# A change to a kernel

A Trainium2 kernel in raw Bass. Each change is traced through the code before it is run; then its result is given, and at the end why.

## The inputs

From the reference program:

~~~python
D_MODEL = 1024
BATCH = 1
SEQ = 2048
DEPTH = 2
DEC_BATCH = 8
DEC_SEQ = 16
PAST_LEN = 128
CHUNK = 64
N_PAST_CHUNKS = 8
PAST_BAND = N_PAST_CHUNKS * CHUNK
BAND = (N_PAST_CHUNKS + 1) * CHUNK
MIX_WIDTH = 3 * D_MODEL // 4
X_WIDTH = D_MODEL // 4
D_INNER = MIX_WIDTH + X_WIDTH
HD_A = 64
H_A = MIX_WIDTH // HD_A
REL_CLIP = 128
DK_B = 128
DV_B = 128
H_B = MIX_WIDTH // DK_B
H_X = 4
HD_X = X_WIDTH // H_X
N_MEM = 256
N_MIXERS = 2
N_A = (DEPTH + 1) // 2
N_B = DEPTH // 2
D_PROJ = 3 * MIX_WIDTH + X_WIDTH + D_INNER
EPS = 1e-6
NEG = -1e30
F32 = jnp.float32
kernel_name = 'hybrid_streaming_encoder_step'
_drawn_inputs = setup_inputs
def setup_inputs(seed: int = 0) -> dict:
    key = jax.random.key(seed)
    ks = jax.random.split(key, 18)
    band_len = min(PAST_BAND, PAST_LEN)
    def nrm(k, shape, s=1.0):
        return s * jax.random.normal(k, shape, F32)
    return {
        'x_prompt': nrm(ks[0], (BATCH, SEQ, D_MODEL)),
        'x_sample': nrm(ks[1], (DEC_BATCH, DEC_SEQ, D_MODEL)),
        'cache_a_k': nrm(ks[2], (N_A, DEC_BATCH, band_len, H_A, HD_A)),
        'cache_a_v': nrm(ks[3], (N_A, DEC_BATCH, band_len, H_A, HD_A)),
        'state_b': nrm(ks[4], (N_B, DEC_BATCH, H_B, DK_B, DV_B), 0.3),
        'cache_mem_k': nrm(ks[5], (DEPTH, DEC_BATCH, N_MEM, H_X, HD_X)),
        'cache_mem_v': nrm(ks[6], (DEPTH, DEC_BATCH, N_MEM, H_X, HD_X)),
        'mem_prompt': nrm(ks[7], (BATCH, N_MEM, D_MODEL)),
        'ln_g': 1.0 + nrm(ks[8], (DEPTH, D_MODEL), 0.02),
        'w_in': nrm(ks[9], (DEPTH, D_MODEL, D_PROJ), D_MODEL ** -0.5),
        'w_out': nrm(ks[10], (DEPTH, D_INNER, D_MODEL), D_INNER ** -0.5),
        'rel_bias_table': nrm(ks[11], (N_A, H_A, 2 * REL_CLIP + 1), 0.5),
        'lower_bounds': nrm(ks[12], (N_B, MIX_WIDTH)),
        'hgrn_norm_g': 1.0 + nrm(ks[13], (N_B, MIX_WIDTH), 0.02),
        'mem_norm_g': 1.0 + nrm(ks[14], (DEPTH, D_MODEL), 0.02),
        'w_mem_kv': nrm(ks[15], (DEPTH, D_MODEL, 2 * X_WIDTH), D_MODEL ** -0.5),
        'final_g': 1.0 + nrm(ks[16], (D_MODEL,), 0.02),
    }
def setup_inputs(seed=0):
    import zlib
    import numpy as np
    out = dict(_drawn_inputs(seed))
    spreads = {}
    factors = {'hgrn_norm_g': 6.024, 'mem_norm_g': 2.773, 'final_g': 2.858}
    for name, (base, spread) in spreads.items():
        noise = np.random.default_rng([zlib.crc32(name.encode()), seed]).standard_normal(out[name].shape)
        drawn = base * np.exp(spread * noise) if base else spread * noise
        out[name] = __import__('jax').numpy.asarray(drawn.astype(out[name].dtype))
    for name, factor in factors.items():
        out[name] = (out[name] * factor).astype(out[name].dtype)
    return out
~~~

## The kernel

This version passes the check below. Parts that the changes do not touch are left out, as marked.

~~~python
from contextlib import ExitStack
import concourse.bass as bass
from concourse import mybir
F32 = mybir.dt.float32
F32R = mybir.dt.float32r
U32 = mybir.dt.uint32
ALU = mybir.AluOpType
ACT = mybir.ActivationFunctionType
AX_X = mybir.AxisListType.X
P = 128
D = 1024
KD = D // P
# ... lines 13 to 17 left out
MIX = 768
MG = MIX // P
HA, HD = 12, 64
HX = 4
NMEM = 256
# ... lines 23 to 25 left out
BAND = 640
# ... lines 27 to 52 left out
def wait(eng, sem, value):
    if not (isinstance(value, int) and value <= 0):
        eng.wait_ge(sem, value)
# ... lines 56 to 67 left out
class Semaphores:
# ... lines 69 to 72 left out
    def __call__(self, name):
        self.held.append(self.ctx.enter_context(self.nc.semaphore(name)))
        return self.held[-1]
    def software(self, name):
        return self._software.enter_context(self.nc.semaphore(name))
# ... lines 78 to 87 left out
        first = [n for n in numbers if n - 1 not in numbers]
# ... lines 89 to 94 left out
        for out, src in self.loads:
            sp.dma_start(out, src).then_inc(self.sem, 16)
    def wait(self, eng):
        eng.wait_ge(self.sem, 16 * len(self.loads))
# ... lines 99 to 109 left out
class Early:
    COUNT, TILES = 5, [TS, 0, 1, 2, 3]
# ... lines 112 to 114 left out
        self.first = Ahead(sem, "pj1_first0")
        self.first.buf = sb_far("pj1_wraw0", [P, KD, 2 * P])
        self.first.loads = [(self.first.buf[:], w_in[1].rearrange("(k p) (c n) -> c p k n", p=P, n=2 * P)[ORDER[0]])]
# ... lines 118 to 141 left out
class Opening:
    RING = 5
# ... lines 144 to 150 left out
        self.vring = sb("pb_v", [P, self.RING, MIX])
        self.raw = [sb(f"pb_raw{i}", [P, KD, P])[:] for i in range(2)]
        self.q = sb("pb_q0", [P, MG, P])
        self.xq = sb("pb_xq0", [P, 2, P])
# ... lines 155 to 171 left out
        for part, at in ((half, 511), (new, 639)):
# ... lines 173 to 181 left out
        for at, to, src, done in ((0, self.raw[0], part(mk, 0, 0), self.s_raw[0]), (1, self.raw[1], part(mk, 0, 1), self.s_raw[0]),
                                  (2, self.vspare[:, 0], part(mv, 0, 0), self.s_val[0]),
                                  (3, self.vspare[:, 1], part(mv, 0, 1), self.s_val[0]),
                                  (4, self.late[0], part(mk, 1, 0), self.s_raw[1]), (5, self.late[1], part(mk, 1, 1), self.s_raw[1]),
                                  (6, self.vspare[:, 2], part(mv, 1, 0), self.s_val[1]),
                                  (7, self.q[:], cols(GQ, MG), self.s_ldq), (8, self.xq[:], cols(GX, 2), self.s_ldq),
# ... lines 188 to 196 left out
        self.ins = sb("sm_in", [P, 4, MIX])
# ... lines 198 to 200 left out
        self.xq = sb("sm_xq", [P, 2, P])
# ... lines 202 to 219 left out
    def step(self, nc, dve, i):
        m, two = 1 << (i - 1), self.two
        if i == 1:
            dve.wait_ge(self.s_q1, 1)
        else:
            dve.wait_ge(self.s_st, i - 1)
            dve.wait_ge(self.s_ca, i - 1)
        n = MIX // (2 * m)
        tot = two(self.tm[m], 1)
        nc.vector.tensor_tensor(two(self.qm[2 * m], m)[:, :, 1], two(self.qm[m], m)[:, :, 1],
                                tot[:, :, 0].to_broadcast([P, n, m]), ALU.mult)
        nc.vector.tensor_tensor(two(self.km[2 * m], m)[:, :, 0], two(self.km[m], m)[:, :, 0],
                                tot[:, :, 1].to_broadcast([P, n, m]), ALU.mult)
        nc.vector.tensor_tensor(self.tm[2 * m].unsqueeze(2), tot[:, :, 0], tot[:, :, 1], ALU.mult).then_inc(self.s_st, 1)
    def carry(self, nc, act, i):
        m, two = 1 << (i - 1), self.two
# ... lines 236 to 242 left out
class Halves:
# ... lines 244 to 251 left out
    def slot(self, i, sb, shadowed):
# ... lines 253 to 292 left out
class Terms:
# ... lines 294 to 296 left out
    ON_DVE, ON_POOL = (0, 1, 3), (5, 6)
# ... lines 298 to 301 left out
        self.raw, self.first = [], []
# ... lines 303 to 340 left out
    def add(self, nc, eng, step):
# ... lines 342 to 347 left out
        on, done = (nc.vector, self.s_dve) if j in self.ON_DVE else (nc.gpsimd, self.s_pool)
# ... lines 349 to 370 left out
        elif j in self.PLAIN:
# ... lines 372 to 399 left out
def hybrid_encoder(nc, x_prompt, x_sample, cache_a_k, cache_a_v, state_b, cache_mem_k, cache_mem_v, mem_prompt,
# ... lines 401 to 404 left out
    with top, nc.allow_non_contiguous_dma(reason="channel vectors onto partitions, and the small bias table"):
        def dram(name, shape):
            return nc.dram_tensor(name, shape, F32, kind="Internal").ap()
        def sb_in(ctx):
            return lambda name, shape, dt=F32: ctx.enter_context(nc.sbuf_tensor(name, shape, dt))
        def sb_far_in(ctx):
            return lambda name, shape, dt=F32: ctx.enter_context(nc.sbuf_tensor(name, shape, dt, side="right"))
        def ps_in(ctx):
            return lambda name, shape, dt=F32: ctx.enter_context(nc.psum_tensor(name, shape, dt))
# ... lines 414 to 507 left out
def begin(nc, sem, sb_in, ps_in, v, x, w, x_of, keep):
# ... lines 509 to 511 left out
    RING, PIECES, PER = 5, 8, 2
# ... lines 513 to 530 left out
        at = max(0, 2 * (s - 1))
# ... lines 532 to 535 left out
    with ExitStack() as ctx:
        sb, ps = sb_in(ctx), ps_in(ctx)
# ... lines 538 to 545 left out
        TP = [[ps(f"bg_tp{i}{h}", [P, 512]) for h in range(2)] for i in range(2)]
        KV = [ps(f"bg_kv{i}", [P, 512]) for i in range(4)]
        with nc.Block() as block:
            @block.sync
            def _(sp):
                def load(s):
                    if s >= RING:
                        sp.wait_ge(s_tp, 2 * (s - RING) + 2)
                    if is_mem(s):
                        t = mem_rows(s)
                        src = v["mem_prompt"][0, t * P:(t + 1) * P]
                    else:
                        src = x_of(order[s])
# ... lines 559 to 775 left out
def project(nc, l, sem, ps_in, v, x, w, x_of, proj, keep, room, early, samp, opening):
    ident, g_ln, neg_half = v["ident"], v["g_ln"], v["neg_half"]
    ALL, TILES = PASSES * STEPS, 4 * (PASSES - 1)
# ... lines 779 to 793 left out
        at = (i - 1) % 2 * P + (SHALF if i < 3 else 0)
# ... lines 795 to 815 left out
    with ExitStack() as ctx:
        ps = ps_in(ctx)
# ... lines 818 to 831 left out
        TP = ps(f"pj{l}_tp", [P, 512])
        SPACE = [B76[:, 0], B76[:, 1], B1[:], B52[:, 1], B4[:], B52[:, 0], TP[:], B3[:]]
        BANK = [B1[:], B52[:, 1], B4[:], B52[:, 0], B3[:], B76[:, 1], B76[:, 0]]
# ... lines 835 to 853 left out
        with nc.Block() as block:
# ... lines 855 to 972 left out
            def _(act):
                def copy(step):
                    q, j = divmod(step, TERMS)
                    n = x.width(q // WPAIRS)
                    act.wait_ge(s_mm, step + 1)
                    if j == 0:
                        if q >= NOUT:
                            act.wait_ge(s_st[q % NOUT], stored(q - NOUT))
                        nc.scalar.copy(halves(q, 0, 0, "both"), twice(BANK[0][:, 0:n], n)).then_inc(s_cp, 1)
                    else:
                        row, h = (1, 0) if j == 1 else (0, 1)
                        nc.scalar.copy(half(q, row, h), BANK[j][:, 0:n]).then_inc(s_cp, 1)
# ... lines 985 to 1060 left out
            def _(dve):
                def combine(step):
# ... lines 1063 to 1065 left out
                    if j == 2:
                        dve.wait_ge(s_cp, 3 * q + 2)
                        to, what, op = halves(q, 0, 0, "down"), twice(BANK[2][:, 0:n], n), ALU.add
                    if j == 3:
                        dve.wait_ge(s_cp, 3 * q + 3)
                        dve.wait_ge(s_cb, 4 * q + 1)
                        to, what, op = halves(q, 0, 0, "both"), B52[:, :, 0:n], ALU.subtract
                    if j == 4:
                        dve.wait_ge(s_cb, 4 * q + 2)
                        to, what, op = halves(q, 0, 1, "down"), twice(BANK[4][:, 0:n], n), ALU.add
                    if j == 6:
                        dve.wait_ge(s_cb, 4 * q + 3)
                        to, what, op = halves(q, 0, 0, "both"), B76[:, :, 0:n], ALU.add
# ... lines 1079 to 1247 left out
        self.xq = sb("hg_xq", [P, 2, P])
# ... lines 1249 to 1259 left out
        for buf, src in ((self.q, self.cols(proj, GQ, MG, t)), (self.f, self.cols(proj, GK, MG, t)), (self.k, self.cols(kgate, 0, MG, t))):
# ... lines 1261 to 1265 left out
def sample_mix(nc, sem, sb_in, sb_far_in, ps_in, v, o_s, woh, wol, wor, samp, ahead):
# ... lines 1267 to 1275 left out
    s_ti, s_ia, s_tk, s_ka, s_kt, s_ke = (sem(f"sm_{n}") for n in ("ti", "ia", "tk", "ka", "kt", "ke"))
    s_sc, s_mn, s_exp, s_xt, s_xp, s_pv = (sem(f"sm_{n}") for n in ("sc", "mn", "exp", "xt", "xp", "pv"))
    s_qz, s_kz, s_o, s_kv, s_dec, s_new = (sem(f"sm_{n}") for n in ("qz", "kz", "o", "kv", "dec", "new"))
    s_sq, s_ms, s_rs, s_rx, s_wh, s_wl, s_wlp = (sem(f"sm_{n}") for n in ("sq", "ms", "rs", "rx", "wh", "wl", "wlp"))
    with ExitStack() as ctx:
        sb, ps = sb_in(ctx), ps_in(ctx)
# ... lines 1282 to 1286 left out
        raw, xq = samp.raw, samp.xq
# ... lines 1288 to 1296 left out
        mn, tot, rx = (sb(f"sm_{n}", [P, HX]) for n in ("mn", "tot", "rx"))
        qz = [sb(f"sm_qz{i}", [P, SB * P]) for i in range(2)]
        seen = sb("sm_se", [P, HX, 512])
        se = [seen[:, u] for u in range(HX)]
# ... lines 1301 to 1304 left out
        X = [XA[:, 512 * i:512 * (i + 1)] for i in range(4)]
        TP = [ps(f"sm_TP{i}", [P, 512]) for i in range(2)]
# ... lines 1307 to 1317 left out
        with nc.Block() as block:
# ... lines 1319 to 1376 left out
            def _(pe):
# ... lines 1378 to 1391 left out
                def six(src, s_done):
                    for c in range(2):
                        for h, hs, at in heads_of(c):
                            ins = nc.tensor.transpose(TP[c][:, at], src[:, hs], ident[:])
                    ins.then_inc(s_done, 1)
# ... lines 1397 to 1408 left out
                def scores(u):
                    if u == 0:
                        pe.wait_ge(s_lx, 16)
                        pe.wait_ge(s_ke, SB)
                        pe.wait_ge(s_cp, 2 * (LEVELS - 1))
                    if u == 2:
                        pe.wait_ge(s_cp, 2 * LEVELS)
                    g, po = u // 2, HD * (u % 2)
                    for qd in range(QUADS):
                        rows = slice(QR * qd, QR * (qd + 1))
                        ins = nc.tensor.matmul(score_bank(u)[rows, :], xq[po:po + HD, g, rows],
                                               kT[qd // 2][po:po + HD, g, 512 * (qd % 2):512 * (qd % 2 + 1)], start=True, stop=True)
                    ins.then_inc(s_sc, 1)
# ... lines 1422 to 1502 left out
            def _(dve):
# ... lines 1504 to 1559 left out
                for h in range(MG):
                    if h + 2 < MG:
                        spread_queries(h + 2)
                    if h == MG - 1:
                        dve.wait_ge(s_sq, MG)
                        nc.vector.tensor_scalar(ms[:], ssq[:], 1.0 / P, EPS, ALU.mult, ALU.add).then_inc(s_ms, 1)
                        dve.wait_ge(s_exp, HX)
# ... lines 1567 to 1583 left out
            def _(act):
                def keys_copy(b):
                    act.wait_ge(s_kt, b + 1)
                    nc.scalar.copy(kT[b // 4][:, :, 2 * P * (b % 4):2 * P * (b % 4 + 1)], TP[b % 2][:].rearrange("p (g n) -> p g n", g=2)).then_inc(s_ke, 1)
                def six_copy(dst, s_turned, s_done):
                    act.wait_ge(s_turned, 1)
                    for c in range(2):
                        nc.scalar.copy(dst[:, 384 * c:384 * c + 384], TP[c][:, 0:384]).then_inc(s_done, 1)
                def exp(u):
                    act.wait_ge(s_mn, u + 1)
                    nc.scalar.activation(se[u][:], se[u][:], ACT.Exp, bias=mn[:, u:u + 1], scale=-1.0,
                                         accum_out=tot[:, u:u + 1]).then_inc(s_exp, 1)
                def probs(u):
                    act.wait_ge(s_xt, u + 1)
                    nc.scalar.copy(pt[u][:], TP[u % 2][:]).then_inc(s_xp, 1)
# ... lines 1599 to 1609 left out
                def weights_high(r):
                    k = ROWS[r]
                    act.wait_ge(s_lw[r], 16)
                    act.wait_ge(s_sc, HX)
# ... lines 1614 to 1638 left out
def prompt_band(nc, l, sem, sb_in, sb_far_in, ps_in, v, early, opening):
    ident, proj, mem_kT, mem_v, seqmask = (v[n] for n in ("ident", "proj", "mem_kT", "mem_v", "seqmask"))
    PAIRS, RING, LOW = KD, Opening.RING, 3
    TILES = NT + 1
    U_ALL = TILES * PAIRS
# ... lines 1644 to 1646 left out
    s_sc, s_min, s_exp, s_rs, s_tp, s_eva, s_evd, s_pv, s_gr = (
        sem(f"pb_{n}") for n in ("sc", "min", "exp", "rs", "tp", "eva", "evd", "pv", "gr"))
    s_tv, s_va, s_vd, s_y, s_yh, s_yl, s_op, s_xadd, s_bias, s_rb = (
        sem(f"pb_{n}") for n in ("tv", "va", "vd", "y", "yh", "yl", "op", "xadd", "bias", "rb"))
    s_kt, s_kea, s_ked, s_tk, s_tka, s_tkd, s_off, s_wl, s_wh = (
        sem(f"pb_{n}") for n in ("kt", "kea", "ked", "tk", "tka", "tkd", "off", "wl", "wh"))
    s_ldk, s_ldx = ([sem(f"pb_{n}{i}") for i in range(2)] for n in ("ldk", "ldx"))
    s_ldq, s_ldv, s_ldg = ([first, sem(f"pb_{n}1")] for n, first in (("ldq", opening.s_ldq), ("ldv", opening.s_ldv), ("ldg", opening.s_ldg)))
    s_raw = opening.s_raw + [sem(f"pb_raw{i}") for i in range(3, PAIRS)]
    s_val = opening.s_val + [sem(f"pb_val{i}") for i in range(3, PAIRS)]
# ... lines 1657 to 1661 left out
    with ExitStack() as ctx:
        sb, ps = sb_in(ctx), ps_in(ctx)
# ... lines 1664 to 1676 left out
        kring = sb("pb_k", [P, MG, RING * P])
        sb("pb_held", [P, opening.HELD])
        vring, tT = opening.vring, opening.vT
        q = [opening.q, sb("pb_q1", [P, MG, P])]
        xq = [opening.xq, sb("pb_xq1", [P, 2, P])]
        gt = [opening.gate, sb("pb_gate1", [P, KD, P])]
        xt = [sb(f"pb_x{i}", [P, D]) for i in range(2)]
        se = [[sb(f"pb_se{i}{h}", [P, BAND]) for h in range(2)] for i in range(2)]
        pt = [[sb(f"pb_pt{i}{h}", [P, BAND + (P if h else 8)]) for h in range(2)] for i in range(2)]
        mn = sb("pb_mn", [P, 4])
# ... lines 1687 to 1690 left out
        rb = [sb(f"pb_rb{i}", [P, P]) for i in range(2)]
        yh = [sb("pb_yh0", [P, KD, P], F32R), yh1]
# ... lines 1693 to 1700 stand in the diff
        kspare = kring[:, 4:6, P:RING * P].rearrange("p g (b n) -> p g b n", n=P)
        own, late = opening.raw, opening.late
        offs = xt[1][:, 0:512]
        KEYS = [own, late, [opening.k2], [own[0]], [late[0]], [vspare[:, 0]], [own[0]], [late[0]]]
        VALS = [[vspare[:, 0], vspare[:, 1]], [vspare[:, 2], kspare], [opening.v2], [own[1]], [late[1]], [vspare[:, 1]],
                [vspare[:, 2]], [own[1]]]
        TURN = [OP[:], SC[0][:, 512:1024], SC[1][:, 512:1024]]
        def turned_half(p):
            at = P + p % 2 * 2 * P
            return slice(at, at + 2 * P)
        def keys_of(p, qd):
            if p == 0:
                return kring[:, qd, P:RING * P]
            return wspare[:, qd] if p == 1 else kring[:, qd, turned_half(p)]
# ... lines 1715 to 1718 left out
        def is_cross(T, p):
            return T > 0 and p >= MG
        def group_of(T, p):
            return p if T else (p - XP) % KD
        def tiles_of(T, p):
            if T == 0:
                return 4 if p < XP else 3
            return min(T, RING) if p < MG else NMEM // P
        def low_of(n):
            return min(LOW, (n + 1) // 2)
        def step(u):
            return divmod(u, PAIRS)
# ... lines 1731 to 1734 left out
        def rounds_before(p):
            return sum(rounds(i) for i in range(p))
# ... lines 1737 to 1747 stand in the diff
        with nc.Block() as block:
            @block.sync
            def _(sp):
# ... lines 1751 to 1753 left out
                def load_queries(T):
                    sp.dma_start(q[T % 2][:], cols(GQ, MG, T)).then_inc(s_ldq[T % 2], 16)
                    sp.dma_start(xq[T % 2][:], cols(GX, 2, T)).then_inc(s_ldq[T % 2], 16)
                def load_keys(T):
                    slot = T % RING
                    sp.dma_start(kring[:, :, slot * P:(slot + 1) * P], cols(GK, MG, T)).then_inc(s_ldk[T % 2], 16)
                def load_values(T):
                    wait(sp, s_tv, T)
                    sp.dma_start(tT[:], cols(GV, MG, T)).then_inc(s_ldv[T % 2], 16)
# ... lines 1763 to 1768 left out
                def cached(bufs, src, g, s_in):
# ... lines 1770 to 1789 left out
                def store_values(T):
                    sp.wait_ge(s_va, T + 1)
                    sp.wait_ge(s_vd, T + 1)
# ... lines 1793 to 1797 left out
                    sp.dma_start(out, vring[:, T % RING]).then_inc(s_vo, 16)
# ... lines 1799 to 1827 left out
                sp.wait_ge(s_sc, 2 * (PAIRS - 1))
# ... lines 1829 to 1837 left out
                for T in range(2, TILES):
                    sp.wait_ge(s_sc, 2 * PAIRS * (T - 1))
                    load_queries(T)
                    load_values(T)
                    if T > RING:
                        sp.wait_ge(s_sc, 2 * (PAIRS * (T - 1) + MG))
                    load_keys(T)
                    if T == 2:
                        sp.wait_ge(s_min, 2 * PAIRS)
# ... lines 1847 to 1851 left out
                sp.wait_ge(s_min, 2 * (PAIRS * NT + MG))
# ... lines 1853 to 1867 left out
            def _(pool):
# ... lines 1869 to 1871 left out
                def spread(u):
# ... lines 1873 to 1875 left out
                    nc.gpsimd.tensor_copy(rb[u % 2][:].rearrange("p (h n) -> p h n", n=HD),
                                          rs[:, at:at + 2].unsqueeze(2).to_broadcast([P, 2, HD])).then_inc(s_rb, 1)
                for u in range(U_ALL):
# ... lines 1879 to 1883 left out
                    pool.wait_ge(s_evd, 2 * u + 2)
# ... lines 1885 to 1901 left out
            def _(pe):
                def keys_turn(p, r):
# ... lines 1904 to 1908 left out
                    for i in range(4):
                        j = 4 * r + i
                        src = KEYS[p][j // 8][:, j % 8]
                        ins = nc.tensor.transpose(TURN[n % 3][:, i * P:(i + 1) * P], src, ident[:])
                    ins.then_inc(s_kt, 1)
                def scores_sample(u, p):
                    done = rounds_before(p + 1)
                    pe.wait_ge(s_kea, (done + 1) // 2)
                    pe.wait_ge(s_ked, done // 2)
                    wait(pe, s_min, 2 * u)
                    for qd in range(QUADS):
                        rows = slice(QR * qd, QR * (qd + 1))
                        for h in range(2):
                            po = HD * h
                            if p < XP:
                                ins = nc.tensor.matmul(SC[h][rows, 0:512], xq[0][po:po + HD, p, rows], keys_of(p, qd)[po:po + HD],
                                                       start=True, stop=True)
                                if qd == QUADS - 1:
                                    ins.then_inc(s_sc, 1)
                            else:
                                nc.tensor.matmul(SC[h][rows, 0:2 * P], q[0][po:po + HD, p - XP, rows], keys_of(p, qd)[po:po + HD],
                                                 start=True, stop=True)
                    if p >= XP:
                        if p == XP:
                            pe.wait_ge(s_ldk[0], 16)
                        for h in range(2):
                            po = HD * h
                            nc.tensor.matmul(SC[h][:, 2 * P:3 * P], q[0][po:po + HD, p - XP], kring[po:po + HD, p - XP, 0:P],
                                             start=True, stop=True).then_inc(s_sc, 1)
                def scores(u):
                    T, p = step(u)
                    if p == 0:
                        pe.wait_ge(s_ldq[T % 2], 32 * (T // 2 + 1))
                        if T:
                            pe.wait_ge(s_ldk[T % 2], 16 * (T // 2 + 1))
# ... lines 1944 to 1979 stand in the diff
                    low = low_of(n)
# ... lines 1981 to 1994 stand in the diff
                    if T == 0 and p == MG + 1 and h == 0:
                        pe.wait_ge(s_va, 2)
                        pe.wait_ge(s_vd, 2)
                    for i in range(n):
# ... lines 1999 to 2004 stand in the diff
                def values_sample(p):
                    pt_of = pt[p % 2]
                    slot = p % 4 * P
                    pe.wait_ge(s_val[p], 16 * (len(VALS[p]) + (1 if p == 1 else 0)))
                    if p >= XP:
                        for h in range(2):
                            c = (p - XP) * P + h * HD
                            nc.tensor.matmul(OB[HD * h:HD * h + HD, slot:slot + P], vring[:, 0, c:c + HD], pt_of[h][:, 2 * P:3 * P],
                                             start=True, stop=False)
                    n = 4 if p < XP else 2
                    for qd in range(QUADS):
                        at = qd * QR
                        for i in range(n):
                            if p < XP:
                                j = (2 * qd + i // 2) * 2 + i % 2
                                if p == 1 and j >= 8:
                                    src = kspare[:, (j - 8) // 4, (j - 8) % 4]
                                else:
                                    src = VALS[p][j // 8][:, j % 8]
                            else:
                                src = VALS[p][0][:, 2 * qd + i]
                            for h in range(2):
                                ins = nc.tensor.matmul(OB[HD * h:HD * h + HD, slot + at:slot + at + QR], src[:, h * HD:(h + 1) * HD],
# ... lines 2028 to 2031 left out
                def values(u):
                    T, p = step(u)
                    n = tiles_of(T, p)
                    pe.wait_ge(s_eva, 2 * u + 2)
                    pe.wait_ge(s_evd, 2 * u + 2)
# ... lines 2037 to 2041 left out
                    slot = slice(p % 4 * P, (p % 4 + 1) * P)
                    for i in range(n):
                        for h in range(2):
                            rows = slice(HD * h, HD * h + HD)
                            if is_cross(T, p):
                                c = 2 * (p - MG) + h
                                val = mem_v[:, l, i, c * HD:(c + 1) * HD]
                            else:
                                val = vring[:, (T + 1 - n + i) % RING, (2 * p + h) * HD:(2 * p + h + 1) * HD]
# ... lines 2051 to 2057 stand in the diff
                    return ins
                def turn_values(T):
# ... lines 2060 to 2066 stand in the diff
                        pe.wait_ge(s_ldk[0], 16)
                        pe.wait_ge(s_va, 1)
                        pe.wait_ge(s_vd, 1)
                    else:
                        pe.wait_ge(s_eva, 2 * U_ALL)
# ... lines 2072 to 2078 stand in the diff
                        half, k = divmod(c, KD)
                        if part == 0 and k == 0:
                            wait(pe, s_xadd, 2 * job + half)
# ... lines 2082 to 2087 left out
                        cs = slice(half * 512, half * 512 + 512)
# ... lines 2089 to 2097 left out
                scores(0)
# ... lines 2099 to 2103 left out
                for p in range(PAIRS):
                    turn(p, 0)
                    if 0 < p < PAIRS - 2:
                        keys_turn(p + 2, 0)
                    scores(p + 1)
                    turn(p, 1)
                    if p + 2 < PAIRS:
# ... lines 2111 to 2114 left out
                scores(PAIRS + 1)
                for u in range(PAIRS, U_ALL, 2):
# ... lines 2117 to 2123 left out
                    if p == MG and T < NT:
                        turn_values(T + 1)
                    turn(u + 1, 1)
# ... lines 2127 to 2136 stand in the diff
            @block.vector
            def _(dve):
# ... lines 2139 to 2148 stand in the diff
                    elif T == 0:
                        if p == XP and h == 0:
                            dve.wait_ge(s_sb, 32 * SB)
                        add = bias[:, 2 * (p - XP) + h, 0:SWIDE]
                    else:
# ... lines 2154 to 2160 stand in the diff
                    dve.wait_ge(s_exp, 2 * u + 2)
                    nc.vector.reciprocal(rs[:, at:at + 2], tot[:, at:at + 2]).then_inc(s_rs, 1)
                def high(u, h):
                    T, p = step(u)
                    n = tiles_of(T, p)
# ... lines 2166 to 2174 left out
                    ins.then_inc(s_evd, 1)
                def keys_high(p, r):
# ... lines 2177 to 2180 left out
                    else:
                        dve.wait_ge(s_sc, 2 * (p - 1))
                        ins = nc.vector.tensor_copy(kring[:, 2 * r:2 * r + 2, turned_half(p)],
                                                    TURN[n % 3].rearrange("p (a n) -> p a n", a=2))
                    ins.then_inc(s_ked, 1)
                def values_high(T):
# ... lines 2187 to 2193 stand in the diff
                def weights_low(i):
                    k = FIRST[i]
# ... lines 2196 to 2210 left out
                def add(job, half):
                    dve.wait_ge(s_op, 2 * job + half + 1)
                    dve.wait_ge(s_ldx[job % 2], 16 * (job // 2 + 1))
                    cs = slice(half * 512, half * 512 + 512)
# ... lines 2215 to 2222 left out
                low_min(0, 0)
                low_min(0, 1)
# ... lines 2225 to 2227 left out
                for p in range(PAIRS):
                    high(p, 0)
                    inverse(p)
                    if p == 4:
                        low_part(0, 0)
                    low_min(p + 1, 0)
                    high(p, 1)
                    low_min(p + 1, 1)
                    if p + 2 < PAIRS:
                        keys_high(p + 2, 1)
                    if chunk_of(p - 1) is not None:
                        weights_low(chunk_of(p - 1))
                    if p % 4 == 3:
                        dve.wait_ge(s_pv, p + 1)
                        dve.wait_ge(s_gr, p + 1)
# ... lines 2243 to 2256 stand in the diff
                    if p == MG and T < NT:
                        values_high(T + 1)
                    if u == PAIRS:
                        weights_low(6)
                    high(u + 1, 1)
                    if p % 4 == 0:
                        low_part(T - 1 if p == 0 else T, 1 - p // 4)
# ... lines 2264 to 2271 stand in the diff
                        dve.wait_ge(s_pv, u + 2)
                        dve.wait_ge(s_gr, u + 2)
# ... lines 2274 to 2287 left out
            def _(act):
                def exp(u, h):
                    T, p = step(u)
                    at = 2 * (u % 2) + h
                    act.wait_ge(s_min, 2 * u + h + 1)
# ... lines 2293 to 2299 stand in the diff
                    T, p = step(u)
                    at = low_of(tiles_of(T, p)) * P
                    act.wait_ge(s_tp, 2 * u + h + 1)
                    nc.scalar.copy(pt[u % 2][h][:, 0:at], turned_to(u, h)[:, 0:at]).then_inc(s_eva, 1)
                def keys_low(p, r):
                    n = rounds_before(p) + r
                    act.wait_ge(s_kt, n + 1)
                    if p < XP:
                        ins = nc.scalar.copy(keys_of(p, r), TURN[n % 3])
                    else:
                        act.wait_ge(s_sc, 2 * (p - 1))
                        ins = nc.scalar.copy(kring[:, 2 * r:2 * r + 2, turned_half(p)], TURN[n % 3].rearrange("p (a n) -> p a n", a=2))
                    ins.then_inc(s_kea, 1)
                def values_low(T):
# ... lines 2314 to 2320 stand in the diff
                        act.wait_ge(s_gr, U_ALL)
                    nc.scalar.copy(dst[:, 0:384], TP[:, 0:384]).then_inc(s_tka, 1)
                def weights_high(i):
                    k = FIRST[i]
                    act.wait_ge(s_w[k], 16)
                    nc.scalar.copy(woh[:, k], wraw[:, k]).then_inc(s_wh, 1)
                def y_high(job, b):
# ... lines 2328 to 2333 left out
                    nc.scalar.copy(yh[job % 2][:, 4 * b:4 * b + 4].rearrange("p k n -> p (k n)"), y_of(y, job, b)
# ... lines 2335 to 2340 left out
                exp(0, 0)
                values_low(0)
                exp(0, 1)
                keys_out_low(0, staged)
                for p in range(PAIRS):
                    low(p, 0)
                    if p + 2 < PAIRS:
# ... lines 2348 to 2351 left out
                    exp(p + 1, 0)
                    if p == MG:
                        values_low(1)
# ... lines 2355 to 2366 stand in the diff
                    if p % 4 == 0:
                        y_high(T - 1 if p == 0 else T, 1 - p // 4)
                    if p == MG and T < NT:
                        values_low(T + 1)
                    low(u + 1, 1)
# ... lines 2372 to 2379 stand in the diff
                    keys_out_low(i + 1, pt[i][1][:] if i < 2 else q[i - 2][:].rearrange("p g n -> p (g n)"))
                early.square(nc, act, 4)
        return s_stx
def prompt_hgrn(nc, l, sem, sb_in, ps_in, v, o_s, woh, wol, wor, ahead):
# ... lines 2384 to 2393 left out
    s_tv, s_ia, s_id, s_kn, s_kna, s_knd, s_kv, s_state = (
# ... lines 2395 to 2398 left out
    s_xs, s_mn, s_exp, s_inv, s_rb, s_xt, s_xa, s_xd, s_pv, s_gm = (
        sem(f"hg_{n}") for n in ("xs", "mn", "exp", "inv", "rb", "xt", "xa", "xd", "pv", "gm"))
    with ExitStack() as ctx:
        sb, ps = sb_in(ctx), ps_in(ctx)
        q, f, k, tT, gt, xq, masks = ahead.q, ahead.f, ahead.k, ahead.vT, ahead.gate, ahead.xq, ahead.own
# ... lines 2404 to 2413 left out
        se = sb("hg_se", [P, HX * NMEM])
        pt = sb("hg_pt", [P, HX * NMEM])
        mn, tot, rs = (sb(f"hg_{n}", [P, HX]) for n in ("mn", "tot", "rs"))
# ... lines 2417 to 2425 left out
        SC = [ps(f"hg_SC{i}", [P, 512]) for i in range(3)]
        TP = ps("hg_TP", [P, 1024])
# ... lines 2428 to 2453 left out
        with nc.Block() as block:
            @block.sync
            def _(sp):
                def load_values(t):
                    wait(sp, s_tv, t)
# ... lines 2459 to 2491 left out
            def _(pool):
# ... lines 2493 to 2501 left out
                def spread(t):
                    pool.wait_ge(s_inv, t + 1)
                    wait(pool, s_kn, 2 * t)
                    nc.gpsimd.tensor_copy(rb[:], rs[:].unsqueeze(2).to_broadcast([P, HX, HD])).then_inc(s_rb, 1)
# ... lines 2506 to 2541 left out
            def _(pe):
                def claim(t, what):
                    n = place_of[t, what]
                    if n >= 3:
                        t0, before = owner[n - 3]
                        if isinstance(before, tuple):
# ... lines 2548 to 2550 left out
                            else:
                                pe.wait_ge(s_exp, HX * t0 + 2 * (c + 1))
# ... lines 2553 to 2608 left out
                def project(job, first, last):
                    for c in range(first, last):
                        half, s = divmod(c, KD)
                        to = sum_of(job, half)
# ... lines 2613 to 2625 left out
                def cross_scores(t):
                    pe.wait_ge(s_ldq, 16 * (t + 1))
                    sc = [claim(t, ("x", c)) for c in range(2)]
                    for g in range(2):
                        for c in range(2):
                            po = HD * c
# ... lines 2632 to 2732 left out
            def _(dve):
# ... lines 2734 to 2789 left out
                def step(t, i):
                    m = 1 << (i - 1)
                    if i == 1:
                        dve.wait_ge(s_q1, t + 1)
                        wait(dve, s_ca, STEPS * t)
                    else:
                        dve.wait_ge(s_st, STEPS * t + i - 1)
                        dve.wait_ge(s_ca, STEPS * t + i - 1)
                    n = MIX // (2 * m)
                    tot_m = two(tm[m], 1)
                    nc.vector.tensor_tensor(two(qm[2 * m], m)[:, :, 1], two(qm[m], m)[:, :, 1],
                                            tot_m[:, :, 0].to_broadcast([P, n, m]), ALU.mult)
                    nc.vector.tensor_tensor(two(km[2 * m], m)[:, :, 0], two(km[m], m)[:, :, 0],
                                            tot_m[:, :, 1].to_broadcast([P, n, m]), ALU.mult)
                    nc.vector.tensor_tensor(tm[2 * m][:].unsqueeze(2), tot_m[:, :, 0], tot_m[:, :, 1], ALU.mult).then_inc(s_st, 1)
# ... lines 2805 to 2823 left out
                def inverse(t):
                    dve.wait_ge(s_exp, HX * t + HX)
                    nc.vector.reciprocal(rs[:], tot[:]).then_inc(s_inv, 1)
# ... lines 2827 to 2901 left out
            def _(act):
# ... lines 2903 to 2929 left out
                def exp(t, c):
                    act.wait_ge(s_mn, 2 * t + c + 1)
                    wait(act, s_inv, t)
                    for g in range(2):
                        h = 2 * g + c
                        nc.scalar.activation(se[:, h * NMEM:(h + 1) * NMEM], SC[bank(t, ("x", c))][:, g * NMEM:(g + 1) * NMEM], ACT.Exp,
                                             bias=mn[:, h:h + 1], scale=-1.0, accum_out=tot[:, h:h + 1]).then_inc(s_exp, 1)
# ... lines 2937 to 3000 left out
def kernel(**inputs):
# ... lines 3002 to 3007 left out
    for name in _INS:
        a = _np.ascontiguousarray(inputs[name])
        arrays[f"in_{name}_dram"] = a
        args.append(nc.dram_tensor(f"in_{name}_dram", a.shape, _mybir.dt.from_np(a.dtype), kind="ExternalInput").ap())
    for i, shape in enumerate(_OUTS):
        args.append(nc.dram_tensor(f"out_{i}_dram", shape, F32, kind="ExternalOutput").ap())
# ... lines 3014 to 3016 left out
~~~

## The check

Each version is built for the chip and then run in the instruction-level simulator with its race detector on. The run must end, and the outputs must be finite and agree with the reference within bounds. A version can fail by a data race, a semaphore race, a deadlock, NaN or inf, wrong values, a read of memory that it has not written, or a refusal by the build. The simulator fills memory that was never written with NaN and refuses most reads of bytes that still belong to an earlier tile.

## Change 1, to the kernel above

~~~diff
--- before.py
+++ after.py
@@ -1693,8 +1693,8 @@
         with ExitStack() as over:
             y = [sb_in(over)("pb_y0", [P, KD, P]), y1]
         yl = [sb("pb_yl0", [P, KD, P], F32R), yl1]
-        SC = [ps(f"pb_SC{h}", [P, 1024]) for h in range(2)]
-        TP = ps("pb_TP", [P, 1024])
+        six = ps("pb_SCTP", [P, 3, 1024])
+        SC, TP = [six[:, 0], six[:, 1]], six[:, 2]
         OB = ps("pb_OB", [P, 512])
         OP = ps("pb_OP", [P, 512])
         vspare = opening.vspare
@@ -1737,11 +1737,24 @@
         def gate_loads(job):
             return 16 * (job // 2 + 1) + (16 if job % 2 == 0 else 0)
         def turned_to(u, h):
-            return TP if u < PAIRS or u % 2 == h else SC[u % 2]
+            return TP if u < PAIRS or u % 2 and h else SC[h]
         def y_of(store, job, b):
             return store[job % 2][:, 4 * b:4 * b + 4].rearrange("p k n -> p (k n)")
-        def cross_at(p):
-            return slice(512 * (p - MG), 512 * (p - MG) + NMEM)
+        FROM = [[0, 640], [1536, 2176]]
+        def pieces_of(T, n, h):
+            found, at = [], 0
+            edge = 3 if h else 4
+            while at < n:
+                slot = (T + 1 - n + at) % RING
+                size = min(2, n - at, RING - slot, edge - at if at < edge else 2)
+                found.append((at, size, slot))
+                at += size
+            return [f for f in found if f[0] >= edge] + [f for f in found if f[0] < edge]
+        def scores_at(u, h, first, count):
+            if u < PAIRS:
+                return SC[h][:, first * P:(first + count) * P]
+            at = FROM[u % 2][h] + first * P
+            return six[:].rearrange("p a n -> p (a n)")[:, at:at + count * P]
         def chunk_of(u):
             return u - 2 if 2 <= u < 2 + KD else None
         staged = gt[1][:, 0:MG].rearrange("p g n -> p (g n)")
@@ -1944,36 +1957,31 @@
                     if T == 0:
                         scores_sample(u, p)
                         return
-                    if u % 2 == 0 and u > PAIRS:
-                        pe.wait_ge(s_eva, 2 * u - 1)
-                        pe.wait_ge(s_evd, 2 * u - 1)
+                    if u == PAIRS:
+                        pe.wait_ge(s_min, 2 * u)
+                    elif u > PAIRS + 1:
+                        pe.wait_ge(s_eva, 2 * u - 1 - u % 2)
+                        pe.wait_ge(s_evd, 2 * u - 1 - u % 2)
                         if p == 0:
                             pe.wait_ge(s_va, T + 1)
                             pe.wait_ge(s_vd, T + 1)
-                    if p == 0:
-                        pe.wait_ge(s_exp, 2 * u)
-                    elif p <= MG:
-                        pe.wait_ge(s_min, 2 * u)
                     if is_cross(T, p):
                         for h in range(2):
                             po = HD * h
-                            nc.tensor.matmul(SC[h][:, cross_at(p)], xq[T % 2][po:po + HD, p - MG],
+                            nc.tensor.matmul(scores_at(u, h, 0, NMEM // P), xq[T % 2][po:po + HD, p - MG],
                                              mem_kT[po:po + HD, l, p - MG], start=True, stop=True).then_inc(s_sc, 1)
                         return
-                    n, at, pieces = tiles_of(T, p), 0, []
-                    oldest = T + 1 - n
-                    while at < n:
-                        slot = (oldest + at) % RING
-                        size = min(2, n - at, RING - slot, 4 - at if at < 4 else 2)
-                        pieces.append((at, size, slot))
-                        at += size
-                    for i, (at, size, slot) in enumerate(pieces):
-                        for h in range(2):
-                            po = HD * h
-                            ins = nc.tensor.matmul(SC[h][:, at * P:(at + size) * P], q[T % 2][po:po + HD, p],
-                                                   kring[po:po + HD, p, slot * P:(slot + size) * P], start=True, stop=True)
-                            if i == len(pieces) - 1:
-                                ins.then_inc(s_sc, 1)
+                    n = tiles_of(T, p)
+                    pieces, sent = [pieces_of(T, n, h) for h in range(2)], [0, 0]
+                    while pieces[0] or pieces[1]:
+                        h = int(not pieces[0] or bool(pieces[1]) and sent[1] < sent[0])
+                        at, size, slot = pieces[h].pop(0)
+                        po = HD * h
+                        ins = nc.tensor.matmul(scores_at(u, h, at, size), q[T % 2][po:po + HD, p],
+                                               kring[po:po + HD, p, slot * P:(slot + size) * P], start=True, stop=True)
+                        sent[h] += size
+                        if not pieces[h]:
+                            ins.then_inc(s_sc, 1)
                 def turn(u, h):
                     T, p = step(u)
                     n = tiles_of(T, p)
@@ -1981,14 +1989,14 @@
                     done = 2 * u + h
                     to = turned_to(u, h)
                     pe.wait_ge(s_exp, done + 1)
-                    if h:
-                        pe.wait_ge(s_rb, u + 1)
-                    if to is not TP:
-                        pe.wait_ge(s_exp if is_cross(T, p | 1) else s_min, 2 * (u | 1) + u % 2 + 1)
-                    else:
-                        free = done if T == 0 or h == 0 else done - 2
-                        wait(pe, s_eva, free)
-                        wait(pe, s_evd, free)
+                    if T == 0:
+                        wait(pe, s_eva, done)
+                        wait(pe, s_evd, done)
+                    elif u % 2 == 0:
+                        pe.wait_ge(s_exp if is_cross(T, p) else s_min, 2 * u + 2 + h)
+                    elif h == 0 and u % 2:
+                        pe.wait_ge(s_eva, 2 * u - 1)
+                        pe.wait_ge(s_evd, 2 * u - 1)
                     if u == 0 and h == 0:
                         pe.wait_ge(s_tka, 1)
                         pe.wait_ge(s_tkd, 1)
@@ -1999,6 +2007,7 @@
                         at = i * P if i < low else 512 + (i - low) * P
                         ins = nc.tensor.transpose(to[:, at:at + P], se[u % 2][h][:, i * P:(i + 1) * P], ident[:])
                     if h:
+                        pe.wait_ge(s_rb, u + 1)
                         at = 512 + (n - low) * P
                         ins = nc.tensor.transpose(to[:, at:at + P], rb[u % 2][:], ident[:])
                     ins.then_inc(s_tp, 1)
@@ -2051,7 +2060,7 @@
                             ins = nc.tensor.matmul(OB[rows, slot], val, pt[u % 2][h][:, i * P:(i + 1) * P],
                                                    start=(i == 0), stop=(i == n - 1))
                     ins.then_inc(s_pv, 1)
-                def six(to, src):
+                def turn_six(to, src):
                     for g in range(MG):
                         at = (g % 3) * P + 512 * (g // 3)
                         ins = nc.tensor.transpose(to[:, at:at + P], src(g), ident[:])
@@ -2060,7 +2069,7 @@
                     pe.wait_ge(s_ldv[T % 2], 16 * (T // 2 + 1))
                     wait(pe, s_eva, 2 * (PAIRS * (T - 1) + MG + 1))
                     wait(pe, s_evd, 2 * (PAIRS * (T - 1) + MG + 1))
-                    six(TP if T < 2 else SC[0], lambda g: tT[:, g]).then_inc(s_tv, 1)
+                    turn_six(TP if T < 2 else SC[1], lambda g: tT[:, g]).then_inc(s_tv, 1)
                 def turn_keys(n, T):
                     slot = T % RING
                     if n == 0:
@@ -2072,7 +2081,7 @@
                         pe.wait_ge(s_evd, 2 * U_ALL)
                         pe.wait_ge(s_tka, n)
                         pe.wait_ge(s_tkd, n)
-                    six(TP, lambda g: kring[:, g, slot * P:(slot + 1) * P]).then_inc(s_tk, 1)
+                    turn_six(TP, lambda g: kring[:, g, slot * P:(slot + 1) * P]).then_inc(s_tk, 1)
                 def project(job, first, last):
                     for n in range(first, last):
                         c, part = divmod(n, 3)
@@ -2127,10 +2136,9 @@
                     project(T - 1, 6 * p + 9, 6 * p + 12)
                     if u + 2 < U_ALL:
                         scores(u + 2)
+                        scores(u + 3)
                     values(u)
                     values(u + 1)
-                    if u + 3 < U_ALL:
-                        scores(u + 3)
                 for i in range(4):
                     turn_keys(i + 1, NT - 3 + i)
                     project(NT, 12 * i, 12 * i + 12)
@@ -2139,10 +2147,10 @@
                 def low_min(u, h):
                     T, p = step(u)
                     at = 2 * (u % 2) + h
-                    dve.wait_ge(s_sc, 2 * u + h + 1)
+                    dve.wait_ge(s_sc, 2 * u + (h + 1 if T == 0 else 2))
                     n = tiles_of(T, p)
                     if is_cross(T, p):
-                        nc.vector.tensor_reduce(mn[:, at:at + 1], SC[h][:, cross_at(p)], AX_X, ALU.min).then_inc(s_min, 1)
+                        nc.vector.tensor_reduce(mn[:, at:at + 1], scores_at(u, h, 0, n), AX_X, ALU.min).then_inc(s_min, 1)
                         return
                     if sampled_cross(T, p):
                         add = offs
@@ -2154,7 +2162,7 @@
                         if p == 0 and h == 0 and T <= 2:
                             dve.wait_ge(s_bias, T)
                         add = bias[:, 2 * p + h, (RING - n) * P:]
-                    nc.vector.tensor_tensor_reduce(se[u % 2][h][:, 0:n * P], SC[h][:, 0:n * P], add, 1.0, 3e38, ALU.add, ALU.min,
+                    nc.vector.tensor_tensor_reduce(se[u % 2][h][:, 0:n * P], scores_at(u, h, 0, n), add, 1.0, 3e38, ALU.add, ALU.min,
                                                    mn[:, at:at + 1]).then_inc(s_min, 1)
                 def inverse(u):
                     at = 2 * (u % 2)
@@ -2187,7 +2195,7 @@
                     dve.wait_ge(s_tv, T + 1)
                     if T == RING:
                         dve.wait_ge(s_vo, 16)
-                    nc.vector.tensor_copy(vring[:, T % RING, 384:MIX], (TP if T < 2 else SC[0])[:, 512:896]).then_inc(s_vd, 1)
+                    nc.vector.tensor_copy(vring[:, T % RING, 384:MIX], (TP if T < 2 else SC[1])[:, 512:896]).then_inc(s_vd, 1)
                 def keys_out_high(n, dst):
                     dve.wait_ge(s_tk, n + 1)
                     nc.vector.tensor_copy(dst[:, 384:MIX], TP[:, 512:896]).then_inc(s_tkd, 1)
@@ -2243,14 +2251,14 @@
                         gate(0, p // 4)
                     if p == MG:
                         values_high(1)
+                low_min(PAIRS + 1, 0)
+                low_min(PAIRS + 1, 1)
+                inverse(PAIRS)
                 for u in range(PAIRS, U_ALL, 2):
                     T, p = step(u)
-                    inverse(u)
-                    low_min(u + 1, 0)
                     high(u, 0)
-                    low_min(u + 1, 1)
+                    inverse(u + 1)
                     high(u, 1)
-                    inverse(u + 1)
                     if u == PAIRS:
                         weights_low(5)
                     high(u + 1, 0)
@@ -2264,8 +2272,10 @@
                     else:
                         add(T - 1, p // 4)
                     if u + 2 < U_ALL:
-                        low_min(u + 2, 0)
-                        low_min(u + 2, 1)
+                        for v in (u + 2, u + 3):
+                            low_min(v, 0)
+                            low_min(v, 1)
+                        inverse(u + 2)
                     if u == PAIRS:
                         weights_low(7)
                     if p % 4 == 2:
@@ -2293,7 +2303,7 @@
                     if u >= 2:
                         act.wait_ge(s_rs, u - 1)
                     n = tiles_of(T, p) * P
-                    src = SC[h][:, cross_at(p)] if is_cross(T, p) else se[u % 2][h][:, 0:n]
+                    src = scores_at(u, h, 0, NMEM // P) if is_cross(T, p) else se[u % 2][h][:, 0:n]
                     nc.scalar.activation(se[u % 2][h][:, 0:n], src, ACT.Exp, bias=mn[:, at:at + 1], scale=-1.0,
                                          accum_out=tot[:, at:at + 1]).then_inc(s_exp, 1)
                 def low(u, h):
@@ -2314,7 +2324,7 @@
                     act.wait_ge(s_tv, T + 1)
                     if T == RING:
                         act.wait_ge(s_vo, 16)
-                    nc.scalar.copy(vring[:, T % RING, 0:384], (TP if T < 2 else SC[0])[:, 0:384]).then_inc(s_va, 1)
+                    nc.scalar.copy(vring[:, T % RING, 0:384], (TP if T < 2 else SC[1])[:, 0:384]).then_inc(s_va, 1)
                 def keys_out_low(n, dst):
                     act.wait_ge(s_tk, n + 1)
                     if n:
@@ -2355,12 +2365,12 @@
                     exp(p + 1, 1)
                     if chunk_of(p) is not None:
                         weights_high(chunk_of(p))
+                exp(PAIRS + 1, 0)
+                exp(PAIRS + 1, 1)
                 for u in range(PAIRS, U_ALL, 2):
                     T, p = step(u)
                     low(u, 0)
-                    exp(u + 1, 0)
                     low(u, 1)
-                    exp(u + 1, 1)
                     if u == PAIRS:
                         weights_high(6)
                     low(u + 1, 0)
@@ -2372,8 +2382,9 @@
                     if u == PAIRS:
                         weights_high(7)
                     if u + 2 < U_ALL:
-                        exp(u + 2, 0)
-                        exp(u + 2, 1)
+                        for v in (u + 2, u + 3):
+                            exp(v, 0)
+                            exp(v, 1)
                 y_high(NT, 1)
                 for i in range(4):
                     early.square(nc, act, i)
~~~

### Trace

**Step 1. Hunks in order.**
- PSUM: `pb_SCTP` [P,3,1024] replaces SC0, SC1 and TP; SC and TP become slices.
- Helpers: `turned_to` changes targets; `cross_at` goes; `FROM`, `pieces_of` and `scores_at` arrive.
- PE `scores`: new s_min/s_eva/s_evd waits; pieces interleave by head.
- PE `turn`: new waits; the s_rb wait moves down.
- `six` becomes `turn_six`; values for T≥2 go to SC[1].
- PE loop: `scores(u + 3)` moves ahead of `values(u)`.
- DVE: `low_min` waits both heads for T>0 and reads `scores_at`; `low_min` and `inverse` move earlier.
- ACT: `exp` moves to the loop end, two units at a time; source becomes `scores_at`.

**Step 2. Space and banks.** 3·1024·4 = 12 KiB is 6 banks; OB and OP make 8, as before. Flat banks are 512 wide: SC[0] is banks 0,1; SC[1] is 2,3; TP is 4,5. For T>0, even u scores sit at 0..640 (h0) and 640..1280 (h1), banks 0,1,2. Odd u sit at 1536..2176 and 2176..2816, banks 3,4,5. The two units' sets are disjoint.

**Step 3. Does a matmul cross a bank?** h0 has edge 4: 0+512 = 512 and 1536+512 = 2048. h1 has edge 3: 640+384 = 1024 and 2176+384 = 2560. `edge - at if at < edge` cuts there. T=5, n=5, slots 1,2,3,4,0: h0 gives (0,2),(2,2),(4,1), sent 4 first; h1 gives (0,2),(2,1),(3,1),(4,1), sent 3,4,0,2. T=8, slots 4,0,1,2,3: h1 gives (0,1),(1,2),(3,2). All tiles are covered, and `RING - slot` stops key wrap.

**Step 4. Two row tiles in one bank?** The Trainium skill's PSUM page says different row tiles must not write one bank together. h0 uses rows 0–63, h1 rows 64–127. With n=5, h0's tile 4 and h1's tiles 0–2 share bank 1 (bank 4 for odd u). T=5 order: h0 t4 (bank 1), h1 t3 (bank 2), h0 t0–1 (bank 0), h1 t4 (bank 2), h1 t0–1 (bank 1). h1's first bank-1 write follows 256 columns on its own rows, while h0 t4 streamed only 128 beside them. T=6: h0 t4, h1 t3–4 (256 columns), h0 t0–1, then h1 t0–1. The same gap holds for T=7, 8, 9, since h1's two tiles past the edge always precede its bank-1 tiles. For n≤4, h0 stays in bank 0. Cross scores use 0..256 and 640..896, banks 0 and 1; odd, banks 3 and 4. The separation is by time rather than a semaphore, so a little risk stays.

**Step 5. Are s_sc counts still meaningful?** A head's increment comes with its last piece, and h0 may finish after h1. `2 * u + (h + 1 if T == 0 else 2)` waits for both. SP's s_sc thresholds are even totals.

**Step 6. Scores over old contents.** u=8: `pe.wait_ge(s_min, 2 * u)` = 16, so all T=0 scores are read; key turns in banks 1 and 3 were drained before `scores_sample` through s_kea/s_ked. u=9 has no wait of its own, yet writes banks 4,5, where `turn(7, 1)` put TP. `values` waits `s_eva, 2 * u + 2` = 16 and s_evd 16, but its call for p=7 lies in lines 2111–2114, left out. It must run for every p, because `if p % 4 == 3: dve.wait_ge(s_pv, p + 1)` asks 8 at p=7 before DVE leaves its loop, and the printed loop resumes with `scores(PAIRS + 1)`. A `values(7)` placed after `scores(9)` would stop DVE at s_pv 8 only if its issue depended on DVE, so the position is not proved; the gap has room for it. TP's value turn for T=1 is covered by `s_va, 2` in `turn(7, 0)`.
Later even u: s_eva, s_evd ≥ 2u−1 is the drain of (u−1,0), freeing banks 0,1; (u−2,1) in bank 2 was counted at 2u−2. Odd u: 2u−2 is the drain of (u−2,1) from TP; bank 3 held (u−3,1), drained earlier. At p=0, s_va and s_vd ≥ T+1 free SC[1] of the value turn, before the following odd unit too.

**Step 7. Turns over live scores.** Even u, h=0 writes banks 0,1: s_min ≥ 2u+2 means both heads are read; cross uses s_exp ≥ 2u+2, since ACT reads PSUM again. h=1 writes banks 2,3: 2u+3 adds head 0 of u+1, sole owner of bank 3. Odd u, h=0 writes SC[0] after s_eva/s_evd ≥ 2u−1, the drain of (u−1,0). Odd h=1 writes TP: `s_exp, done + 1` = 2u+2 follows the minima of both heads and the cross reads. For T=0 the wait equals the former `free`.
`turn_values(T+1)` at p=6 waits for drain of (PAIRS·T+6, 1), the former user of SC[1]; bank 3's scores were already consumed for that turn.

**Step 8. ACT against DVE in one bank.** ACT `low` reads bank 0, 2 or 4; DVE `high` reads 1, 3 or 5. A later `low_min` needs scores that waited on both drains. Cross `exp` of h0 is in bank 0 or 3 while `low_min` of h1 is in 1 or 4. No pair meets.

**Step 9. SBUF reuse.** `low_min(u+2)` writes se[u%2] after `high(u, 1)`, which waited for the transposes; `low_min(u+3)` likewise follows `high(u+1, 1)`. `exp(u+3)` needs s_rs ≥ u+2, given by `inverse(u+1)`, so tot is free. `inverse(u+2)` overwrites rs of u after s_tp 2u+2, and `turn(u, 1)` still waits s_rb u+1 before reading rb. mn of u was read before `turn(u)`. pt of u−2 is read by `values(u−2)` before the turns of u on PE, whose completions are in order.

**Step 10. Can the queues stop?** Start: `scores(8)` is ahead of `turn(7, 1)`, so `low_min(8, 0)` asking 18 before `high(7, 1)` is met. Then DVE `low_min(9)`, ACT `exp(9)` with s_rs 8 from `inverse(7)`, DVE `inverse(8)`. Loop: `turn(u, 1)` needs `low_min(u+1, 0)`, already in the preamble or previous trip. `scores(u+3)` needs drain (u+1,1), ahead of `low_min` on DVE and ahead of `exp` on ACT. `inverse(u+2)` needs exp(u+2,1), which needs only those minima and older inverses. The gate's s_pv u+2 comes from values that no longer precede scores but need nothing from it. Last trip u=134: both score calls and all `u + 2` work are skipped together. Pool's waits are partly left out; values(u) followed turn(u+1,1) before too.

**Step 11. Names and operands.** `turn_six` replaces both printed calls of the function, and slices of an access pattern serve as before. DVE reads one PSUM input beside SBUF `bias`; a two-bank read was already 0..640. `scores_at` for cross gives 256 columns.

**Step 12. Weighing.** No certain fault was found. The riskiest new access is `scores(9)` into TP, closed by `values`' s_eva/s_evd waits if it sits in the left-out lines before it; next is the shared bank of step 4, parted by piece order. The forecast is a pass.

Verdict before the run: it passes the check (chance of passing: 77 in 100).

### Result

The version failed with a data race.

~~~text
PsumBankConflict: PSUM bank conflict (core 0): PE WRITE(pb_SCTP) and the earlier PE WRITE(pb_SCTP) both use PSUM bank 1, partitions 0-31, and nothing orders them: the earlier instruction is PE instruction #5942 and engine PE is only synchronized with PE instructions through #5935. PSUM collision: two Tensor Engine matmuls from different row tiles (stationary operands at SBUF partitions 0 and 64, tiling mode 64x128) write the same PSUM bank quadrant (partitions 0-127 and 0-127) without ordering. The PE array runs different row tiles of one tiling mode concurrently; on trn2 this is NRT error 1004 (PSUM_COLLISION) at 4 or more fp32 columns per matmul and silently wrong sums at 1-2 columns.
Prior Instruction I-13644 :  PE Matmult wait:S[pb_vd]>=6 out=[dt.float32@pb_SCTP_set+512:[[3072, 128], [1, 128]]] in=[dt.float32@pb_k_set:[[3840, 64], [1, 128]], dt.float32@pb_q1_set:[[768, 64], [1, 128]]] start_tensor_calc=True stop_tensor_calc=True tile_size=(64, 128) tile_position=(0, 0) 
Current Instruction I-13648 :  PE Matmult out=[dt.float32@pb_SCTP_set+640:[[3072, 128], [1, 256]]] in=[dt.float32@pb_k_set+245888:[[3840, 64], [1, 256]], dt.float32@pb_q1_set+49152:[[768, 64], [1, 128]]] start_tensor_calc=True stop_tensor_calc=True tile_size=(64, 128) tile_position=(64, 0) 
~~~

## Trying a fix

Step 4 named this pair but took distance in time for order. The earlier write, at column 512, is 128 wide on rows 0–63: head 0's tile 4. The current one, at 640, is 256 wide on rows 64–127: head 1's tiles 0–1. `pb_vd>=6` and `pb_q1` give T=5, p=0, u=40. The `while pieces[0] or pieces[1]` loop sends them as its first and fifth matmuls, both into bank 1, with no wait between. `FROM` set this off. Two heads of five tiles cannot have separate banks among three, so PE needs completion of tile 4 before head 1's tiles below 3. Increments on each head's last piece come too late for that; `s_sc` can instead count the unit's first and last matmul. Odd units share bank 4 through the same loop.

~~~diff
--- before.py
+++ after.py
@@ -1977,10 +1977,12 @@
                         h = int(not pieces[0] or bool(pieces[1]) and sent[1] < sent[0])
                         at, size, slot = pieces[h].pop(0)
+                        if n == RING and h and at < 3:
+                            pe.wait_ge(s_sc, 2 * u + 1)
                         po = HD * h
                         ins = nc.tensor.matmul(scores_at(u, h, at, size), q[T % 2][po:po + HD, p],
                                                kring[po:po + HD, p, slot * P:(slot + size) * P], start=True, stop=True)
+                        if sent == [0, 0] or not (pieces[0] or pieces[1]):
+                            ins.then_inc(s_sc, 1)
                         sent[h] += size
-                        if not pieces[h]:
-                            ins.then_inc(s_sc, 1)
                 def turn(u, h):
                     T, p = step(u)
~~~

With five tiles, the first matmul is always head 0's tile 4, and its increment makes 2u+1, which head 1 awaits before entering the shared bank. The last matmul makes 2u+2, so totals stay two per unit, and `low_min` already waits for both. The new risks are a left-out reader of an odd `s_sc` total and an ordering fault in units after T=5 that this one hid. Both look small, so a pass is expected. Chance of passing: 83 in 100.

The patched version passed the check.

The pass confirms that the completion wait closes the conflict and that two `s_sc` increments per unit still serve every reader; the patched version was not run on a chip. It cures the fault: only five-tile units wait, and only for head 0's tile 4. PE now holds its queue there until that tile has completed, and a unit's first increment no longer marks the end of a head. No printed reader of these units relies on that mark, since `low_min` waits for both increments. The printed code shows no other place to mend.

## Why change 1 failed

The rule is on the Trainium skill's PSUM page: different row tiles may not write one bank together, and software must order them. Before the change, `SC[h][:, at * P:(at + size) * P]` kept each head in banks of its own, so its alternating heads needed no order.

Overlapping writes of two row tiles of one tiling mode to the same PSUM bank quadrant raise an error on a chip at 4 or more fp32 columns per matmul, as here. Whether these two, with three matmuls between them, would overlap there is unclear (not run).

The trace in hindsight. Step 4 found the exact pair and the exact T=5 order, then closed it with "The separation is by time rather than a semaphore, so a little risk stays". It assumed that 256 columns streamed on head 1's rows order that head behind 128 columns on head 0's. The PSUM page asks software for synchronization between row tiles, and the TensorE page describes matmuls of different row groups running concurrently. The loop over `pieces` prints no wait, so its text was enough to forecast the failure.

Step 12 then ranked the place second, behind `scores(9)` into TP, which no message reports and which the patched version passed with unchanged. Step 6 also overstates that access: at u=9 there is one tile, so head 1 writes 2176..2304, which is bank 4 alone and not banks 4 and 5. The failure does not turn on it. The recounts in steps 2 and 3 hold.

To carry over. When outputs of matmuls from different row tiles, such as two heads at SBUF partitions 0 and 64, are packed closer in PSUM, list the banks and partitions that each writes. Where two row tiles of one tiling mode write the same bank on the same partitions, the later matmul must be ordered after the completion of the earlier one, as by a semaphore wait, because a gap of other matmuls does not order them.
